# Last row chunk of the MLP down projection: the K order of its first products and the handling of its final column block

A Trainium2 kernel in Tile, reviewed for correctness before it was run.

## The reference

~~~python
import math
import jax, jax.numpy as jnp
from jax import lax
import numpy as np
D_MODEL = 1024
BATCH = 1
SEQ = 512
DEPTH = 2
HEAD_DIM = 64
N_SLOTS = D_MODEL // HEAD_DIM
SB_HEADS = N_SLOTS // 2
SB_WIDTH = SB_HEADS * HEAD_DIM
DIFF_HEADS = N_SLOTS // 4
DIFF_VDIM = 2 * HEAD_DIM
DIFF_WIDTH = DIFF_HEADS * DIFF_VDIM
DIFF_QK_WIDTH = DIFF_HEADS * 2 * HEAD_DIM
EVEN_IN = 3 * SB_WIDTH + 2 * DIFF_QK_WIDTH + DIFF_WIDTH
DIL_HEADS = N_SLOTS
ODD_IN = 3 * DIL_HEADS * HEAD_DIM
DIL_BRANCHES = ((128, 1), (512, 4), (2048, 16))
W_MAX = 2048
Q_BLOCK = 128
NUM_BUCKETS = 32
MAX_DISTANCE = 128
D_FF = 4 * D_MODEL
PLE_DIM = 256
N_EVEN = (DEPTH + 1) // 2
N_ODD = DEPTH // 2
NORM_EPS = 1e-6
SUBLN_EPS = 1e-5
NEG = -1e30
kernel_name = "hybrid_stickbreak_diff_dilated_trunk"
def rmsnorm(x, g, eps=NORM_EPS):
    x32 = x.astype(jnp.float32)
    y = x32 * lax.rsqrt(jnp.mean(x32 * x32, axis=-1, keepdims=True) + eps) * g.astype(jnp.float32)
    return y.astype(x.dtype)
def t5_bucket(dist):
    n = jnp.maximum(dist, 0)
    max_exact = NUM_BUCKETS // 2
    nf = jnp.maximum(n, 1).astype(jnp.float32)
    large = max_exact + (jnp.log(nf / max_exact) / math.log(MAX_DISTANCE / max_exact)
                         * (NUM_BUCKETS - max_exact)).astype(jnp.int32)
    large = jnp.minimum(large, NUM_BUCKETS - 1)
    return jnp.where(n < max_exact, n, large)
def even_mixer(h, w_in, w_out, lq1, lk1, lq2, lk2, subln_g, t5_table, layer_idx):
    B, S, _ = h.shape
    f32 = jnp.float32
    proj = h @ w_in
    cuts = np.cumsum([SB_WIDTH, SB_WIDTH, SB_WIDTH, DIFF_QK_WIDTH, DIFF_QK_WIDTH]).tolist()
    qa, ka, va, qb, kb, vb = jnp.split(proj, cuts, axis=-1)
    qa = qa.reshape(B, S, SB_HEADS, HEAD_DIM).astype(f32)
    ka = ka.reshape(B, S, SB_HEADS, HEAD_DIM).astype(f32)
    va = va.reshape(B, S, SB_HEADS, HEAD_DIM).astype(f32)
    qb = qb.reshape(B, S, DIFF_HEADS, 2, HEAD_DIM).astype(f32)
    kb = kb.reshape(B, S, DIFF_HEADS, 2, HEAD_DIM).astype(f32)
    vb = vb.reshape(B, S, DIFF_HEADS, DIFF_VDIM).astype(f32)
    scale = HEAD_DIM ** -0.5
    lambda_init = 0.8 - 0.6 * math.exp(-0.3 * layer_idx)
    lam = (jnp.exp(jnp.sum(lq1.astype(f32) * lk1.astype(f32)))
           - jnp.exp(jnp.sum(lq2.astype(f32) * lk2.astype(f32))) + lambda_init)
    table = t5_table.astype(f32)
    kpos = jnp.arange(S)
    def block(i):
        t0 = i * Q_BLOCK
        qpos = t0 + jnp.arange(Q_BLOCK)
        rel = qpos[:, None] - kpos[None, :]
        qa_b = lax.dynamic_slice_in_dim(qa, t0, Q_BLOCK, axis=1)
        z = jnp.einsum('bqhd,bkhd->bhqk', qa_b, ka) * scale
        strict = rel > 0
        log_keep = jnp.where(strict, -jax.nn.softplus(z), 0.0)
        later = lax.cumsum(log_keep, axis=3, reverse=True) - log_keep
        w_sb = jnp.where(strict, jnp.exp(jax.nn.log_sigmoid(z) + later), 0.0)
        o_sb = jnp.einsum('bhqk,bkhd->bqhd', w_sb, va)
        qb_b = lax.dynamic_slice_in_dim(qb, t0, Q_BLOCK, axis=1)
        sc = jnp.einsum('bqhmd,bkhmd->bhmqk', qb_b, kb) * scale
        bias = table[t5_bucket(rel)]
        bias = bias[..., SB_HEADS:].reshape(Q_BLOCK, S, DIFF_HEADS, 2).transpose(2, 3, 0, 1)
        sc = jnp.where(rel >= 0, sc + bias, NEG)
        prob = jax.nn.softmax(sc, axis=-1)
        attn = prob[:, :, 0] - lam * prob[:, :, 1]
        o_d = jnp.einsum('bhqk,bkhd->bqhd', attn, vb)
        o_d = rmsnorm(o_d, subln_g, SUBLN_EPS) * (1.0 - lambda_init)
        return jnp.concatenate([o_sb.reshape(B, Q_BLOCK, SB_WIDTH),
                                o_d.reshape(B, Q_BLOCK, DIFF_WIDTH)], axis=-1)
    o = lax.map(block, jnp.arange(S // Q_BLOCK))
    o = o.transpose(1, 0, 2, 3).reshape(B, S, SB_WIDTH + DIFF_WIDTH).astype(h.dtype)
    return o @ w_out
def odd_mixer(h, w_in, w_out, t5_table):
    B, S, _ = h.shape
    f32 = jnp.float32
    q, k, v = jnp.split(h @ w_in, 3, axis=-1)
    q = q.reshape(B, S, DIL_HEADS, HEAD_DIM).astype(f32)
    k = k.reshape(B, S, DIL_HEADS, HEAD_DIM).astype(f32)
    v = v.reshape(B, S, DIL_HEADS, HEAD_DIM).astype(f32)
    pad = ((0, 0), (W_MAX, 0), (0, 0), (0, 0))
    kp = jnp.pad(k, pad)
    vp = jnp.pad(v, pad)
    scale = HEAD_DIM ** -0.5
    table = t5_table.astype(f32)
    def block(i):
        t0 = i * Q_BLOCK
        q_b = lax.dynamic_slice_in_dim(q, t0, Q_BLOCK, axis=1)
        outs, lses = [], []
        for (w, r) in DIL_BRANCHES:
            L = w + Q_BLOCK
            nq, nk = Q_BLOCK // r, L // r
            k_s = lax.dynamic_slice_in_dim(kp, t0 + W_MAX - w, L, axis=1).reshape(B, nk, r, DIL_HEADS, HEAD_DIM)
            v_s = lax.dynamic_slice_in_dim(vp, t0 + W_MAX - w, L, axis=1).reshape(B, nk, r, DIL_HEADS, HEAD_DIM)
            q_s = q_b.reshape(B, nq, r, DIL_HEADS, HEAD_DIM)
            sc = jnp.einsum('bqchd,bkchd->bhcqk', q_s, k_s) * scale
            dist = w + (jnp.arange(nq)[:, None] - jnp.arange(nk)[None, :]) * r
            keypos = t0 - w + jnp.arange(nk)[None, :] * r + jnp.arange(r)[:, None]
            valid = ((dist >= 0) & (dist <= w))[None] & (keypos >= 0)[:, None, :]
            bias = table[t5_bucket(dist)].transpose(2, 0, 1)[:, None]
            sc = jnp.where(valid, sc + bias, NEG)
            lse = jax.nn.logsumexp(sc, axis=-1, keepdims=True)
            pr = jnp.exp(sc - lse)
            o = jnp.einsum('bhcqk,bkchd->bqchd', pr, v_s).reshape(B, Q_BLOCK, DIL_HEADS, HEAD_DIM)
            lse = lse[..., 0].transpose(0, 3, 2, 1).reshape(B, Q_BLOCK, DIL_HEADS)
            outs.append(o)
            lses.append(lse)
        wts = jax.nn.softmax(jnp.stack(lses, axis=0), axis=0)
        o = jnp.sum(wts[..., None] * jnp.stack(outs, axis=0), axis=0)
        return o.reshape(B, Q_BLOCK, DIL_HEADS * HEAD_DIM)
    o = lax.map(block, jnp.arange(S // Q_BLOCK))
    o = o.transpose(1, 0, 2, 3).reshape(B, S, DIL_HEADS * HEAD_DIM).astype(h.dtype)
    return o @ w_out
def setup_inputs(seed: int = 0) -> dict:
    key = jax.random.key(seed)
    ks = jax.random.split(key, 24)
    nrm = jax.random.normal
    f32 = jnp.float32
    D = D_MODEL
    return {
        "x": nrm(ks[0], (BATCH, SEQ, D), f32),
        "p": nrm(ks[1], (DEPTH, BATCH, SEQ, PLE_DIM), f32),
        "t5_table": 0.5 * nrm(ks[2], (NUM_BUCKETS, N_SLOTS), f32),
        "w_in_even": nrm(ks[3], (N_EVEN, D, EVEN_IN), f32) * D ** -0.5,
        "w_out_even": nrm(ks[4], (N_EVEN, SB_WIDTH + DIFF_WIDTH, D), f32) * (SB_WIDTH + DIFF_WIDTH) ** -0.5,
        "lambda_q1": 0.1 * nrm(ks[5], (N_EVEN, HEAD_DIM), f32),
        "lambda_k1": 0.1 * nrm(ks[6], (N_EVEN, HEAD_DIM), f32),
        "lambda_q2": 0.1 * nrm(ks[7], (N_EVEN, HEAD_DIM), f32),
        "lambda_k2": 0.1 * nrm(ks[8], (N_EVEN, HEAD_DIM), f32),
        "subln_g": 1.0 + 0.02 * nrm(ks[9], (N_EVEN, DIFF_VDIM), f32),
        "w_in_odd": nrm(ks[10], (N_ODD, D, ODD_IN), f32) * D ** -0.5,
        "w_out_odd": nrm(ks[11], (N_ODD, DIL_HEADS * HEAD_DIM, D), f32) * (DIL_HEADS * HEAD_DIM) ** -0.5,
        "norm_mix_g": 1.0 + 0.02 * nrm(ks[12], (DEPTH, D), f32),
        "norm_mlp_g": 1.0 + 0.02 * nrm(ks[13], (DEPTH, D), f32),
        "w_mlp_up": nrm(ks[14], (DEPTH, D, D_FF), f32) * D ** -0.5,
        "w_mlp_down": nrm(ks[15], (DEPTH, D_FF, D), f32) * D_FF ** -0.5,
        "norm_ple_g": 1.0 + 0.02 * nrm(ks[16], (DEPTH, D), f32),
        "w_ple_gate": nrm(ks[17], (DEPTH, D, D), f32) * D ** -0.5,
        "w_ple_proj": nrm(ks[18], (DEPTH, PLE_DIM, D), f32) * PLE_DIM ** -0.5,
        "final_norm_g": 1.0 + 0.02 * nrm(ks[19], (D,), f32),
    }
def reference(x, p, t5_table, w_in_even, w_out_even, lambda_q1, lambda_k1, lambda_q2, lambda_k2,
              subln_g, w_in_odd, w_out_odd, norm_mix_g, norm_mlp_g, w_mlp_up, w_mlp_down,
              norm_ple_g, w_ple_gate, w_ple_proj, final_norm_g):
    h = x
    for i in range(DEPTH):
        hn = rmsnorm(h, norm_mix_g[i])
        if i % 2 == 0:
            e = i // 2
            h = h + even_mixer(hn, w_in_even[e], w_out_even[e], lambda_q1[e], lambda_k1[e],
                               lambda_q2[e], lambda_k2[e], subln_g[e], t5_table, i)
        else:
            o = i // 2
            h = h + odd_mixer(hn, w_in_odd[o], w_out_odd[o], t5_table)
        hn = rmsnorm(h, norm_mlp_g[i])
        u = jnp.square(jax.nn.relu(hn @ w_mlp_up[i]))
        h = h + u @ w_mlp_down[i]
        gate = jax.nn.sigmoid(rmsnorm(h, norm_ple_g[i]) @ w_ple_gate[i])
        h = h + (p[i] @ w_ple_proj[i]) * gate
    return rmsnorm(h, final_norm_g)
_drawn_inputs = setup_inputs
def setup_inputs(seed=0):
    import zlib
    import numpy as np
    out = dict(_drawn_inputs(seed))
    spreads = {}
    factors = {'lambda_q1': 8.0,
     'lambda_k2': 2.956,
     'subln_g': 5.209,
     'norm_mix_g': 2.82,
     'norm_mlp_g': 2.744,
     'norm_ple_g': 8.0,
     'final_norm_g': 2.841}
    for name, (base, spread) in spreads.items():
        noise = np.random.default_rng([zlib.crc32(name.encode()), seed]).standard_normal(out[name].shape)
        drawn = base * np.exp(spread * noise) if base else spread * noise
        out[name] = __import__('jax').numpy.asarray(drawn.astype(out[name].dtype))
    for name, factor in factors.items():
        out[name] = (out[name] * factor).astype(out[name].dtype)
    return out
~~~

## The kernel before

This version deadlocked:

~~~text
DeadlockException: Deadlock detected!
Tile tp_1070_6157 (needed by I-6162, InstMatmult from kernel.py::211) is waiting for a slot of tag 'tp' of pool 'psum' (bufs=2); all of that tag's slots are held by tp_1068_6107, tp_1069_6108.
Tile raw_1184_6770 (needed by I-6771, InstDMACopy from kernel.py::90) is waiting for a slot of tag 'raw' of pool 'wpool' (bufs=2); all of that tag's slots are held by raw_1151_6534, raw_1174_6644.
Tile wh_1154_6540 (needed by I-6542, InstActivation from kernel.py::97) is waiting for a slot of tag 'wh' of pool 'wpool' (bufs=3); all of that tag's slots are held by wh_1145_6476, wh_1147_6480, wh_1152_6536.
If the tiles on a line above must be live at the same time, raise bufs= for their tag or give some of them another tag.
  line 929, in kernel: with _tile.TileContext(nc) as tc:
~~~

Parts that the change does not touch are left out, as marked.

~~~python
import math
from contextlib import ExitStack
from itertools import chain
import numpy as np
import concourse.bass as bass
import concourse.tile as tile
from concourse import mybir
from concourse.masks import make_identity
from concourse._compat import with_exitstack
F32 = mybir.dt.float32
F32R = mybir.dt.float32r
I32 = mybir.dt.int32
AF = mybir.ActivationFunctionType
ALU = mybir.AluOpType
AX = mybir.AxisListType
P = 128
D = 1024
S = 512
KT = D // P
QT = S // P
HD = 64
FF = 4 * D
PLE = 256
DEPTH = 2
NORM_EPS = 1e-6
SUBLN_EPS = 1e-5
LAMBDA_INIT = 0.8 - 0.6 * math.exp(-0.3 * 0)
BIG = 1e30
UL = 640
WARM = 10
PVLAG = 2
GROUPS = ((2, 3, 0, 1), (0, 1, 2, 3))
# ... lines 33 to 57 left out
):
# ... lines 59 to 63 left out
    cpool = ctx.enter_context(tc.tile_pool(name="cpool", bufs=1))
    dpool = ctx.enter_context(tc.tile_pool(name="dpool", bufs=1, space=bass.MemoryType.DRAM))
    wpool = ctx.enter_context(tc.tile_pool(name="wpool", bufs=2))
    apool = ctx.enter_context(tc.tile_pool(name="apool", bufs=8))
    spool = ctx.enter_context(tc.tile_pool(name="spool", bufs=8))
    psum = ctx.enter_context(tc.tile_pool(name="psum", bufs=2, space=bass.MemoryType.PSUM))
    def const(shape, name, dtype=F32):
        return cpool.tile(shape, dtype, tag=name, name=name)
    T_BUFS = {"e": 5, "tmp": 1, "tmp2": 3}
    mix = []
    def t2k(tag, pool=None, dtype=F32):
        return (pool or (mix[0] if tag in ("tmp", "tmp2") else spool)).tile([P, S], dtype, tag=tag, name=nm(tag), bufs=T_BUFS.get(tag, 2))
    def col(name="c"):
        return spool.tile([P, 1], F32, tag="col", name=nm(name), bufs=24)
    PS_BUFS = {"mm": 2, "sc": 2, "tp": 2, "pv": 2}
    def ps(tag):
        return psum.tile([P, S], F32, tag=tag, name=nm(tag), bufs=PS_BUFS[tag])
# ... lines 81 to 87 left out
    def wload(src):
        raw = wpool.tile([P, src.shape[-1]], F32, tag="raw", name=nm("raw"), bufs=2)
        nc.sync.dma_start(raw, src)
        return raw
    def wsplit(raw, i, nk, n, pool=None):
        bufs = 3 if pool is None else 4
        hi = (pool or wpool).tile([P, nk, n], F32R, tag="wh", name=nm("wh"), bufs=bufs)
        lo = (pool or wpool).tile([P, nk, n], F32R, tag="wl", name=nm("wl"), bufs=bufs)
# ... lines 96 to 114 left out
    def lin(acc, wh, wl, ahl, k0, nk, start=True, stop=True):
        for k in range(nk):
            ah, al = ahl[k0 + k]
            mm3(acc, wh[:, k], wl[:, k], ah, al, start and k == 0, stop and k == nk - 1)
    def lin_units(accs, ws, ahl, k0, nk, outer):
        pairs = [(i, k) for k in range(nk) for i in range(len(accs))] if outer else \
# ... lines 121 to 128 left out
    LEAD = 8.0
    def interleave(units, total, steps):
        spent, at = -LEAD, 0
        for cost in units:
            spent += cost
            while at < len(steps) and at * (total - LEAD) < spent * len(steps):
                steps[at]()
                at += 1
# ... lines 137 to 139 left out
    def split_tile(src, scale=None, bufs=8):
        hi = apool.tile([P, S], F32R, tag="hi", name=nm("hi"), bufs=bufs)
        lo = apool.tile([P, S], F32R, tag="lo", name=nm("lo"), bufs=bufs)
# ... lines 143 to 182 left out
    def order(later, earlier):
        tc.add_manual_dep(
# ... lines 185 to 187 left out
    class Norm:
        def __init__(self, kind, layer):
            self.kind, self.layer, self.hl, self.acc = kind, layer, {}, None
        def done(self, k, stats=True, dma=None):
            self.hl[k] = split_tile(h[k], gcol(self.kind, self.layer, k))
            if stats:
                self.stats(k, dma=dma)
        def stats(self, k, after=(), dma=None):
            sq = dma if dma is not None and self.acc is not None else t2k("e" if self.acc else "rstd")
            act = nc.scalar.activation(sq, h[k], AF.Square)
            for a in after:
# ... lines 199 to 226 left out
    def tok_cols(rstd):
# ... lines 228 to 230 left out
        rc = spool.tile([P, QT], F32, tag="rcol", name=nm("rcol"), bufs=2)
# ... lines 232 to 245 left out
    raw0 = wpool.tile([P, 2 * KT * P], F32, tag="raw", name=nm("raw"), bufs=2)
    raw0v = raw0.rearrange("p (i k c) -> p i k c", i=2, k=KT)
    src0 = w_in[0, 0].rearrange("p (i k c) -> p i k c", i=2, k=KT)
    blk0 = [tuple(wpool.tile([P, KT, P], F32R, tag=t, name=nm(t), bufs=3) for t in ("wh", "wl")) for _ in range(2)]
# ... lines 250 to 255 left out
    for k in range(KT):
        norm.done(k, stats=False)
        if k in chunks:
            for i, (hi, lo) in enumerate(blk0):
# ... lines 260 to 262 left out
    urow = dpool.tile([2, 16, UL], F32, tag="urow", name="urow")
    def prepare():
        a, b, c, d = (mix[0].tile([P, S], F32, tag="bias", name=nm("prep"), bufs=4) for _ in range(4))
# ... lines 266 to 289 left out
    pjd = dpool.tile([DEPTH, KT, P, S], F32, tag="pjd", name="pjd")
    def ple_units(layer):
        raw = wpool.tile([P, 2 * KT * P], F32, tag="raw", name=nm("raw"), bufs=2)
# ... lines 293 to 295 left out
        for c in range(2):
            wh, wl = wsplit(raw, c, 2, 512)
            for i in range(4):
# ... lines 299 to 306 left out
                t = mix[0].tile([P, S], F32, tag="bias", name=nm("pjt"), bufs=4) if i % 2 else t2k("tmp2")
                nc.scalar.activation(t, acc, AF.Copy)
                nc.sync.dma_start(pjd[layer, 4 * c + i], t)
    KLB = 2
    kl_i = [0]
    def mixer(layer, norm, nxt):
        st = ExitStack()
        mpool = st.enter_context(tc.tile_pool(name=f"mpool{layer}", bufs=2))
        mix[:] = [mpool]
        klz = [[mpool.tile([P, S], F32R, tag=f"klz{s}{x}", name=nm("klz"), bufs=1) for x in range(KLB)]
# ... lines 317 to 320 left out
        NSLOT = 13
        pth = [mpool.tile([P, NSLOT, P], F32R, tag=f"pth{i}", name=nm("pth"), bufs=1) for i in range(2)]
        ptl = [mpool.tile([P, NSLOT, P], F32R, tag=f"ptl{i}", name=nm("ptl"), bufs=1) for i in range(2)]
# ... lines 324 to 339 left out
        oT = [mpool.tile([P, S], F32, tag=f"o{k}", name=nm("o"), bufs=1) for k in range(KT)]
        def project(g, cur):
# ... lines 342 to 344 left out
            v = mpool.tile([P, QT, 512], F32R, tag="v", name=nm("v"), bufs=2)
            def values():
# ... lines 347 to 349 left out
                for half in range(2):
                    wh, wl = wsplit(raw, half, 4, 256)
                    if half and "rcol" not in stat:
                        stat["rcol"] = tok_cols(stat["rstd"])
                    for t in range(QT):
                        for k in range(4):
                            ah, al = ahl[4 * half + k]
                            tk = slice(t * P, (t + 1) * P)
                            mm3(accs[t], ah[:, tk], al[:, tk], wh[:, k], wl[:, k],
                                half == 0 and k == 0 and t % 2 == 0, half == 1 and k == 3 and t % 2 == 1)
                            yield 1.0
                        if half == 1 and t % 2 == 1:
                            evacuate_values(t - 1, accs[t - 1])
                            evacuate_values(t, accs[t])
# ... lines 364 to 375 left out
            def queries_keys():
                qscale = -0.5 * HD ** -0.5 if kind == "sb" else 0.5 * HD ** -0.5
                qk, waiting = [], []
                for isq in (True, False):
                    src = next_block()
                    lo_eng[0] = nc.vector if start else nc.gpsimd
                    blk = blk0 if isq and start and not layer else block(src, KT, P)
                    lo_eng[0] = nc.gpsimd
                    accs = [ps(lead_in.pop(0)) if start else ps("mm") for _ in range(2)]
                    if start and isq:
                        yield from lin_units(accs, blk, ahl, 0, KT, True)
                        waiting = accs
                        continue
                    if start and not layer:
                        prepare()
                    for i, acc in enumerate(accs):
# ... lines 392 to 398 left out
            def evacuate(isq, i, acc, qk, qscale):
# ... lines 400 to 403 left out
                if isq:
                    qq = []
                    for a, b in ((lower, upper), (upper, lower)):
                        q = mpool.tile([P, S], F32R, tag="qq", name=nm("qq"), bufs=5)
# ... lines 408 to 411 left out
                else:
                    for s, (a, b) in enumerate(((lower, upper), (upper, lower))):
                        kl = klz[s][kl_i[0] % KLB]
                        kh = mpool.tile([P, S], F32R, tag="kh", name=nm("kh"), bufs=5)
# ... lines 416 to 437 left out
        def load_bias(slot):
            bt = mpool.tile([P, S], F32, tag="bias", name=nm("bias"), bufs=4)
# ... lines 440 to 475 left out
        def attend(g, kind, v, heads):
            LAG = 3
# ... lines 478 to 481 left out
            def weights(x, i, evict):
                n = P * (i + 1)
                if kind == "diff":
# ... lines 485 to 487 left out
                    s, r = (spool.tile([P, 2], F32, tag="cols", name=nm("cols"), bufs=12) for _ in range(2))
# ... lines 489 to 503 left out
                    nc.vector.tensor_scalar(e[:, 0:n], e[:, 0:n], r, None, op0=ALU.mult)
                    return e
                evict()
                sp = scores(heads[x], i, masked=True)
                e = t2k("e")
                kp = t2k("e")
                nc.scalar.activation(e[:, 0:n], sp[:, 0:n], AF.Sigmoid)
                sg = nc.scalar.activation(kp[:, 0:n], sp[:, 0:n], AF.Sigmoid, scale=-1.0)
                sig_tail[:] = [sg.ins]
                kr = kp[:, 0:n][:, ::-1]
                nc.vector.tensor_tensor_scan(kr, kr, kr, 1.0, op0=ALU.mult, op1=ALU.bypass)
                nc.vector.tensor_tensor(e[:, 0:n - 1], e[:, 0:n - 1], kp[:, 1:n], op=ALU.mult)
                return e
            def combine(x):
                hi, lo = pth[pts[x]], ptl[pts[x]]
                if kind == "diff":
                    vh = lambda j: v[:, j, P * x:P * x + P]
                    vl = lambda j: v[:, j, 256 + P * x:256 + P * x + P]
                    op = pv([(vh, hi), (vh, lo), (vl, hi)])
                    o = oT[2 * g + x]
                    nc.scalar.activation(o, op, AF.Copy)
                    return
                vs = lambda j: v[:, j, P * x:P * x + P]
                op = pv([(vs, hi), (vs, lo)])
                a = slice(64 * (x % 2), 64 * (x % 2) + 64)
                b = slice(64 - 64 * (x % 2), 128 - 64 * (x % 2))
                o = oT[2 * g + x // 2]
                nc.scalar.activation(o[a], op[b], AF.Copy)
                nc.vector.tensor_tensor(o[a], op[a], o[a], op=ALU.add)
            def subnorm(x):
                o = oT[2 * g + x]
                hi, rs, lo = t2k("tmp2", dtype=F32R), t2k("tmp2"), t2k("tmp2", dtype=F32R)
                nc.scalar.activation(rs, o, AF.Square)
                nc.scalar.activation(hi, rs, AF.Copy)
                nc.vector.tensor_tensor(lo, rs, hi.bitcast(F32), op=ALU.subtract)
                mp = ps("pv")
                nc.tensor.matmul(mp, ones_r, hi, start=True, stop=False)
                nc.tensor.matmul(mp, ones_r, lo, start=False, stop=True)
                rsqrt(rs, t2k("tmp2"), mp, SUBLN_EPS, eps_s, scale=float(D // P))
                nc.vector.scalar_tensor_tensor(o, o, gsub, rs, op0=ALU.mult, op1=ALU.mult)
            def step(n):
                m = n - LAG
                evict = lambda: None
                if 0 <= m < QT * nh:
                    tp = transpose(ready.pop(m), m % QT)
                    evict = lambda: transposed(tp, m % QT, pts[m // QT])
                if n < QT * nh:
                    ready[n] = weights(n // QT, n % QT, evict)
                else:
                    evict()
                m = n - LAG - PVLAG
                if m >= 0 and m % QT == QT - 1 and m // QT < nh:
                    combine(m // QT)
                m -= 2
                if kind == "diff" and m >= 0 and m % QT == QT - 1 and m // QT < nh:
                    subnorm(m // QT)
            return [(lambda n=n: step(n)) for n in range(QT * nh + LAG + PVLAG + 2 * (kind == "diff"))]
        groups = GROUPS[layer]
        tiles = [2 * g + d for g in groups for d in range(2)]
        ohl = []
        def spread(units, every):
            for x, cost in enumerate(units):
                if x % every == 0 and len(ohl) < 6:
                    ohl.append(split_tile(oT[tiles[len(ohl)]]))
                yield cost
        def out_first():
            for c in range(4):
                blk = block(w_outa[layer, c], 6, P)
                accs = [ps("mm") for _ in range(2)]
                for k, i in [(k, i) for k in range(6) for i in range(2)] if c == 0 else \
                        [(k, i) for i in range(2) for k in range(6)]:
                    if k == len(ohl):
                        ohl.append(split_tile(oT[tiles[k]]))
                    mm3(accs[i], blk[i][0][:, k], blk[i][1][:, k], *ohl[k], k == 0, k == 5)
                    yield 2.0
                    if k == 5:
                        nc.vector.tensor_tensor(h[2 * c + i], h[2 * c + i], accs[i], op=ALU.add)
        cur = []
        run(project(groups[0], cur))
        for n, g in enumerate(groups[1:]):
            steps = attend(*cur)
            cur = []
            if layer == 0 and n == 2:
                interleave(chain(ple_units(0), project(g, cur)), 132.0, steps)
            else:
                interleave(project(g, cur), 100.0, steps)
        if layer == 0:
            interleave(chain(spread(ple_units(1), 2), out_first()), 100.0, attend(*cur))
        else:
            interleave(out_first(), 72.0, attend(*cur))
        ohl += [split_tile(oT[k]) for k in tiles[6:8]]
        for c, (wh, wl) in enumerate(block(w_outb[layer], 2, 512)):
            for i in range(4):
                acc = ps_wide()
                cs = slice(i * P, (i + 1) * P)
                lin(acc, wh[:, :, cs], wl[:, :, cs], ohl, 6, 2)
                nc.vector.tensor_tensor(h[4 * c + i], h[4 * c + i], acc, op=ALU.add)
                nxt.done(4 * c + i)
        st.close()
    HW = S // 2
    T1, B11, T3, B21, B22, T2, T4 = range(7)
    def mlp(layer, fpool, norm, nxt):
        ahl = norm.parts()
        rstd = []
        NCH = 4
        sides = [[fpool.tile([P, S], F32, tag=f"side{x}{c}", name=nm("side"), bufs=1) for x in range(2)] for c in range(4)]
        hidden, spare, b12, low = {}, [], [], []
        def up(ch, c):
            blk = block(w_up[layer, 4 * ch + c], KT, P)
            accs = [ps_wide() for _ in range(2)]
            run(lin_units(accs, blk, ahl, 0, KT, ch == 0 and c == 0))
            if not rstd:
                rstd.append(norm.finish(use_tables(sig_tail) if layer == 0 else None))
            u = fpool.tile([P, 7, HW], F32, tag="u", name=nm("u"), bufs=1)
            uh = fpool.tile([P, 7, HW], F32R, tag="uh", name=nm("uh"), bufs=5)
            ul = fpool.tile([P, 7, HW], F32R, tag="ul", name=nm("ul"), bufs=5)
            for i, acc in enumerate(accs):
                ui = u[:, B11 + 2 * i:B11 + 2 * i + 2].rearrange("p a c -> p (a c)")
                nc.vector.scalar_tensor_tensor(ui, acc, 0.0, rstd[0], op0=ALU.max, op1=ALU.mult)
                nc.scalar.activation(ui, ui, AF.Square, scale=0.5)
            nc.vector.tensor_tensor(
                u[:, T1:T3 + 1:2], u[:, B11:B22 + 1:3], u[:, T3:T3 + 1].to_broadcast([P, 2, HW]), op=ALU.subtract)
            nc.vector.scalar_tensor_tensor(
                u[:, T2], u[:, T1], -1.0, u[:, B22], op0=ALU.mult, op1=ALU.subtract)
            nc.vector.scalar_tensor_tensor(
                u[:, T4], u[:, T2], -1.0, u[:, B21], op0=ALU.mult, op1=ALU.subtract)
            nc.scalar.activation(uh, u, AF.Copy)
            nc.vector.tensor_tensor(ul, u, uh.bitcast(F32), op=ALU.subtract)
            hidden[ch, c] = (uh, ul)
        def down(ch, c):
            src = w_down[layer, 4 * ch + c]
            raw = wload(src)
            rv = raw.rearrange("p (s k c) -> p s (k c)", s=4, k=4)
            A12, A22, A21, A11 = range(4)
            last = ch == NCH - 1
            s13 = fpool.tile([P, 2, S], F32, tag="s13", name=nm("s13"), bufs=1)
            s24 = fpool.tile([P, 2, S], F32, tag="s24", name=nm("s24"), bufs=1)
            if last:
                sv = src.rearrange("p (s c) -> p s c", s=4)
                for x in range(2):
                    nc.sync.dma_start(s13[:, x], sv[:, A21])
                nc.gpsimd.dma_start(s13, sv[:, A22:A11 + 1:2], accum_op=ALU.add)
            else:
                nc.vector.tensor_tensor(s13[:, 0], rv[:, A21], rv[:, A22], op=ALU.add)
                nc.vector.tensor_tensor(s13[:, 1], rv[:, A21], rv[:, A11], op=ALU.add)
            nc.vector.tensor_tensor(s24[:, 0], s13[:, 0], rv[:, A11], op=ALU.add)
            nc.vector.tensor_tensor(s24[:, 1], s24[:, 0], rv[:, A12], op=ALU.add)
            def split(src):
                n = src.shape[1]
                if n == 2:
                    hi, lo = (wpool.tile([P, 2, 4, P], F32R, tag=t, name=nm(t), bufs=3) for t in ("wh", "wl"))
                else:
                    hi, lo = (t2k("e", dtype=F32R).rearrange("p (s k c) -> p s k c", s=1, k=4) for _ in range(2))
                src = src.rearrange("p s (k c) -> p s k c", k=4)
                nc.scalar.activation(hi, src, AF.Copy)
                low[:] = [nc.vector.tensor_tensor(lo, src, hi.bitcast(F32), op=ALU.subtract).ins]
                return hi, lo
            us = [hidden[ch, k] for k in range(4)]
            banks = [ps_wide() for _ in range(4)]
            def product(bank, half, w, x, t, start, stop, ks=range(4)):
                wh, wl = w
                acc = banks[bank][:, half * HW:half * HW + HW]
                for k in ks:
                    uh, ul = us[k]
                    mm3(acc, wh[:, x, k], wl[:, x, k], uh[:, t], ul[:, t], start and k == 0, stop and k == 3)
            if last:
                stage = [fpool.tile([P, 7 * HW], F32, tag="u", name=nm("u"), bufs=1), 0]
            def collect(dst, src, sign=1.0):
                t = stage[0][:, stage[1]:stage[1] + src.shape[-1]]
                stage[1] += src.shape[-1]
                nc.scalar.activation(t, src, AF.Copy, scale=sign)
                nc.gpsimd.dma_start(dst, t, accum_op=ALU.add)
            def total(x, bank):
                if ch == 0:
                    nc.scalar.activation(sides[c][x], banks[bank], AF.Copy)
                elif not last:
                    nc.vector.tensor_tensor(sides[c][x], sides[c][x], banks[bank], op=ALU.add)
                else:
                    collect(sides[c][x], banks[bank])
            w13, w24, w11 = split(s13), split(s24), split(rv[:, A11:A11 + 1])
            for ks in (range(4),):
                product(0, 0, w13, 0, T1, True, False, ks)
                product(0, 1, w24, 0, T2, False, True, ks)
                product(1, 0, w13, 1, T3, True, False, ks)
                product(1, 1, w11, 0, B11, False, True, ks)
            total(0, 0)
            total(1, 1)
            product(2, 1, w24, 1, B22, True, False)
            w = split(rv[:, A12:A22 + 1])
            product(2, 0, w, 0, B21, False, True)
            nc.vector.tensor_tensor(h[2 * c], h[2 * c], banks[2], op=ALU.add)
            product(3, 0, w, 1, T4, True, True)
            nc.vector.tensor_tensor(h[2 * c + 1][:, 0:HW], h[2 * c + 1][:, 0:HW], banks[3][:, 0:HW], op=ALU.subtract)
            if last and c:
                finished(c - 1)
        def down_last(c):
            blk = block(w_down[layer, 4 * (NCH - 1) + c], KT, P)
            low.clear()
            finished(c - 1)
            for i, (wh, wl) in enumerate(blk):
                acc = ps_wide()
                for m in range(4):
                    uh, ul = hidden[NCH - 1, m]
                    bh, bl = b12[m]
                    for r, rows in enumerate((((acc[:, 0:HW], uh[:, B11], ul[:, B11]), (acc[:, HW:S], bh, bl)),
                                              ((acc, *(x[:, B21:B22 + 1].rearrange("p a c -> p (a c)") for x in (uh, ul))),))):
                        k = 2 * m + r
                        for lh, x in ((wh, 1), (wh, 2), (wl, 1)):
                            for row in rows:
                                nc.tensor.matmul(row[0], lh[:, k], row[x], start=k == 0 and x == 1 and lh is wh and row is rows[0],
                                                 stop=k == KT - 1 and lh is wl)
                nc.vector.tensor_tensor(h[2 * c + i], h[2 * c + i], acc, op=ALU.add)
                nxt.done(2 * c + i)
        def finished(c):
            side_sums(c, low)
            for i in range(2):
                nxt.done(2 * c + i, dma=sides[c][i] if c < 2 else None)
        def side_sums(c, after=()):
            left, right = slice(0, HW), slice(HW, S)
            (s1t1, s2t2), (s3t3, a11b11) = ((x[:, left], x[:, right]) for x in sides[c])
            h11, h12, h21, h22 = (h[2 * c + i][:, x] for i in range(2) for x in (left, right))
            for dst, x, op in ((h11, a11b11, ALU.add), (s2t2, a11b11, ALU.add), (h12, s2t2, ALU.add), (s3t3, s2t2, ALU.add),
                               (h21, s3t3, ALU.subtract), (h12, s1t1, ALU.add), (s3t3, s1t1, ALU.add),
                               (h22, s3t3, ALU.subtract)):
                ins = nc.vector.tensor_tensor(dst, dst, x, op=op).ins
                for a in after:
                    order(ins, a)
        for c in range(4):
            up(0, c)
        for ch in range(1, NCH):
            up(ch, 0)
            for c in range(4):
                down(ch - 1, c)
            for c in range(1, 4):
                up(ch, c)
        side_sums(3)
        for c in range(3):
            down(NCH - 1, c)
        finished(2)
        nxt.done(6)
        nxt.done(7)
    def ple_proj(layer, pool):
        pj = []
        for i in range(KT):
            t = pool.tile([P, S], F32, tag=f"pj{i}", name=nm("pj"), bufs=1)
            nc.sync.dma_start(t, pjd[layer, i])
            pj.append(t)
        return pj
    def ple_t(layer, fpool, pj, norm, nxt):
        ahl = norm.parts()
        for c in range(4):
            blk = block(w_gate[layer, c], KT, P)
            accs = [ps_wide() for _ in range(2)]
            run(lin_units(accs, blk, ahl, 0, KT, c == 0))
            if c == 0:
                rstd = norm.finish()
            for i, acc in enumerate(accs):
                k = 2 * c + i
                gt = t2k("gt", fpool)
                nc.vector.tensor_tensor(gt, acc, rstd, op=ALU.mult)
                sg = nc.scalar.activation(gt, gt, AF.Sigmoid, scale=-0.5)
                sig_tail[:] = [sg.ins]
                nc.vector.tensor_tensor(gt, gt, pj[k], op=ALU.mult)
                nc.vector.tensor_tensor(h[k], h[k], gt, op=ALU.add)
                nxt.done(k)
    def ple_final(layer, fpool, pj, norm):
        gb = fpool.tile([P, D], F32, tag="gb", name=nm("gb"), bufs=1)
        nc.sync.dma_start(gb, bass.AP(tensor=final_norm_g.tensor, offset=final_norm_g.offset, ap=[[0, P], [1, D]]))
        ahl = norm.parts()
        hk = []
        for t in range(QT):
            ht = fpool.tile([P, D], F32, tag=f"ht{t}", name=nm("ht"), bufs=1)
            for c in range(2):
                tp = ps("tp")
                for k in range(4):
                    nc.tensor.transpose(tp[:, k * P:(k + 1) * P], h[4 * c + k][:, t * P:(t + 1) * P], ident)
                nc.vector.tensor_copy(ht[:, 512 * c:512 * c + 512], tp)
            hk.append(ht)
        ssq = [fpool.tile([P, 3], F32, tag=f"ssq{t}", name=nm("ssq"), bufs=1) for t in range(QT)]
        done = []
        def finish(t, r, after=()):
            cp = nc.scalar.activation(hk[t][:, 0:512], hk[t][:, 0:512], AF.Copy, scale=r)
            nc.sync.dma_start(out[0, t * P:(t + 1) * P, 0:512], hk[t][:, 0:512])
            sc = nc.vector.scalar_tensor_tensor(
                hk[t][:, 512:1024], hk[t][:, 512:1024], r, gb[:, 512:1024], op0=ALU.mult, op1=ALU.mult)
            if after:
                order(cp.ins, after[0].ins)
                order(sc.ins, after[1].ins)
            nc.sync.dma_start(out[0, t * P:(t + 1) * P, 512:1024], hk[t][:, 512:1024])
        for c in range(2):
            gw = []
            for half in range(2):
                raw = wload(w_gate[layer, 2 * c + half])
                for b in range(2):
                    gw.append(wsplit(raw, b, 2, 512, pool=fpool))
            parts = [[(0, 512)]] * QT if c == 0 else [[(0, 512)]] * (QT - 1) + [[(0, 256), (256, 256)]]
            accs = [[ps_wide() for _ in pt] for pt in parts]
            def contract(t, b, i):
                tk = slice(t * P, (t + 1) * P)
                c0, n = parts[t][i]
                wh, wl = gw[b]
                for k in range(2):
                    ah, al = ahl[2 * b + k]
                    mm3(accs[t][i][:, 0:n], ah[:, tk], al[:, tk], wh[:, k, c0:c0 + n], wl[:, k, c0:c0 + n],
                        b == 0 and k == 0, b == 3 and k == 1)
            if c == 0:
                for b in range(4):
                    for t in range(QT):
                        contract(t, b, 0)
                    if b == 1:
                        rcol = tok_cols(norm.finish())
            for t in range(QT):
                last = c == 1 and t == QT - 1
                for i, (c0, n) in enumerate(parts[t]):
                    if c == 1:
                        for b in range(4):
                            contract(t, b, i)
                    gt = t2k("gt", fpool)[:, 0:n]
                    hs = hk[t][:, 512 * c + c0:512 * c + c0 + n]
                    sg = nc.scalar.activation(gt, accs[t][i][:, 0:n], AF.Sigmoid, scale=rcol[:, t:t + 1])
                    nc.vector.tensor_tensor(gt, gt, pj[4 * c + t][:, c0:c0 + n], op=ALU.mult)
                    ad = nc.vector.tensor_tensor(hs, hs, gt, op=ALU.add)
                    nc.scalar.activation(gt, hs, AF.Square, accum_out=ssq[t][:, c + i:c + i + 1])
                if c == 0:
                    nc.gpsimd.tensor_tensor(hk[t][:, 0:512], hk[t][:, 0:512], gb[:, 0:512], op=ALU.mult)
                    continue
                m, r, w = (spool.tile([P, 1], F32, tag="fin", name=nm("fin"), bufs=6) for _ in range(3))
                sq = ssq[t]
                nc.vector.tensor_tensor(m, sq[:, 0:1], sq[:, 1:2], op=ALU.add)
                nc.vector.tensor_scalar(m, m, 1.0 / D, NORM_EPS, op0=ALU.mult, op1=ALU.add)
                if last:
                    tables = use_tables([sg.ins])
                    ln = nc.scalar.activation(r, sq[:, 2:3], AF.Ln, scale=1.0 / D, bias=m)
                    order(ln.ins, tables)
                    ex = nc.scalar.activation(r, r, AF.Exp, scale=-0.5)
                    nc.vector.scalar_tensor_tensor(m, sq[:, 2:3], 1.0 / D, m, op0=ALU.mult, op1=ALU.add)
                    newton(r, m, w)
                else:
                    rsqrt_cols(r, m, w)
                done.append((t, r))
                if t < QT - 2:
                    finish(*done.pop())
        for t, r in done[::-1]:
            finish(t, r, () if t == QT - 1 else (ex, ad))
    sig_tail = []
    for layer in range(DEPTH):
        n_mlp, n_ple, n_next = Norm(1, layer), Norm(2, layer), Norm(0, layer + 1)
        mixer(layer, norm, n_mlp)
        lo_eng[0] = nc.vector
        with tc.tile_pool(name=f"fpool{layer}", bufs=1) as fpool:
            mlp(layer, fpool, n_mlp, n_ple)
        with tc.tile_pool(name=f"gpool{layer}", bufs=1) as gpool:
            pj = ple_proj(layer, gpool)
            if layer < DEPTH - 1:
                ple_t(layer, gpool, pj, n_ple, n_next)
            else:
                ple_final(layer, gpool, pj, n_ple)
        norm = n_next
        lo_eng[0] = nc.gpsimd
def _pack(w, rows, c0, n, subs, split_rows=False):
    t = np.stack([w[r * P:(r + 1) * P, c0:c0 + n] for r in rows], axis=1)
    if split_rows:
        t = t.reshape(P, subs, len(rows) // subs, n)
    else:
        t = t.reshape(P, len(rows), subs, n // subs).transpose(0, 2, 1, 3)
    return t.reshape(P, -1)
def _pack4(w, r0, c0):
    t = w[r0 * P:(r0 + 8) * P, c0:c0 + 2 * P].reshape(4, 2, P, 2, P)
    return np.stack([t[:, j, :, i].transpose(1, 0, 2) for i, j in ((0, 1), (1, 1), (1, 0), (0, 0))], axis=1).reshape(P, -1)
def _feeds(a):
    tiles = [[2 * g + d for g in gs for d in range(2)] for gs in GROUPS]
    all8 = range(KT)
    w_in = []
    for layer, w in enumerate((a["w_in_even"][0], a["w_in_odd"][0])):
        blocks = []
        for j, g in enumerate(GROUPS[layer]):
            if layer:
                q, k, v = 256 * g, D + 256 * g, 2 * D + 256 * g
            elif g < 2:
                q, k, v = 256 * g, 512 + 256 * g, 1024 + 256 * g
            else:
                q, k, v = 1536 + 256 * (g - 2), 2048 + 256 * (g - 2), 2560 + 256 * (g - 2)
            qk = [_pack(w, all8, c, 256, 2) for c in (q, k)]
            vv = [_pack(w, all8, v, 256, 2, True)]
            blocks += vv + qk if j else qk + vv
        w_in.append(blocks)
    w_out = (a["w_out_even"][0], a["w_out_odd"][0])
    up, down, gate, proj = (a[n] for n in ("w_mlp_up", "w_mlp_down", "w_ple_gate", "w_ple_proj"))
    layers = range(DEPTH)
    gs = [a[n].reshape(DEPTH * KT, P) for n in ("norm_mix_g", "norm_mlp_g", "norm_ple_g")] + [a["subln_g"]]
    onehot, offs = _consts()
    feeds = {
        "xT": a["x"][0].T.reshape(KT, P, S),
        "pT": a["p"][:, 0].transpose(0, 2, 1).reshape(DEPTH, 2, P, S),
        "gvec": np.concatenate(gs, axis=0).T,
        "t5_table": a["t5_table"],
        "lambdas": np.concatenate([a[n] for n in ("lambda_q1", "lambda_q2", "lambda_k1", "lambda_k2")], axis=0),
        "w_in": np.array(w_in),
        "w_outa": np.array([[_pack(w_out[l], tiles[l][:6], 256 * c, 256, 2) for c in range(4)] for l in layers]),
        "w_outb": np.array([_pack(w_out[l], tiles[l][6:], 0, D, 2) for l in layers]),
        "w_up": np.array([[_pack(up[l], all8, 256 * c, 256, 2) for c in range(16)] for l in layers]),
        "w_down": np.array([[_pack(down[l], range(8 * ch, 8 * ch + 8), 256 * c, 256, 2) if (ch, c) == (3, 3) else
                             _pack4(down[l], 8 * ch, 256 * c) for ch in range(4) for c in range(4)] for l in layers]),
        "w_gate": np.array([[_pack(gate[0], all8, 256 * c, 256, 2) for c in range(4)],
                            [_pack(gate[1], range(4 * hf, 4 * hf + 4), 512 * c, 512, 2, True)
                             for c in range(2) for hf in range(2)]]),
        "w_proj": np.array([_pack(proj[l], range(2), 0, D, 2) for l in layers]),
        "final_norm_g": a["final_norm_g"],
        "onehot": onehot,
        "offs": offs,
    }
    return {n: np.ascontiguousarray(v) for n, v in feeds.items()}
_OUTS = [((1, S, D), "float32")]
def kernel(**inputs):
    import concourse.bacc as _bacc
    import concourse.tile as _tile
    from concourse.bass_utils import run_bass_kernel_spmd as _run
    nc = _bacc.Bacc("TRN2", target_bir_lowering=False, num_devices=1)
    arrays, args = {}, []
    for name, a in _feeds({n: np.asarray(v) for n, v in inputs.items()}).items():
        arrays[f"in_{name}_dram"] = a
        args.append(nc.dram_tensor(f"in_{name}_dram", a.shape, mybir.dt.from_np(a.dtype), kind="ExternalInput").ap())
    for i, (shape, dtype) in enumerate(_OUTS):
        dt = mybir.dt.from_np(np.dtype(dtype))
        args.append(nc.dram_tensor(f"out_{i}_dram", shape, dt, kind="ExternalOutput").ap())
# ... lines 929 to 933 left out
~~~

## The change

The MLP down projection is a Winograd-style two-by-two product, run per row chunk `ch` and column block `c`. The change lets the first block of the last chunk start on hidden parts 0 to 2 and take part 3 in a second pass, so the tensor engine need not wait for the newest hidden tile. The final block (3, 3) now goes through the same `down` routine as the others and is closed by `finished(3)`, so all four column blocks are computed and handed to the next norm.

~~~diff
--- before.py
+++ after.py
@@ -680,9 +680,9 @@
                     nc.vector.tensor_tensor(sides[c][x], sides[c][x], banks[bank], op=ALU.add)
                 else:
                     collect(sides[c][x], banks[bank])
             w13, w24, w11 = split(s13), split(s24), split(rv[:, A11:A11 + 1])
-            for ks in (range(4),):
+            for ks in ((0, 1, 2), (3,)) if last and c == 0 else (range(4),):
                 product(0, 0, w13, 0, T1, True, False, ks)
                 product(0, 1, w24, 0, T2, False, True, ks)
                 product(1, 0, w13, 1, T3, True, False, ks)
                 product(1, 1, w11, 0, B11, False, True, ks)
@@ -738,11 +738,10 @@
                 up(ch, c)
         side_sums(3)
         for c in range(3):
             down(NCH - 1, c)
-        finished(2)
-        nxt.done(6)
-        nxt.done(7)
+        down(3,3)
+        finished(3)
     def ple_proj(layer, pool):
         pj = []
         for i in range(KT):
             t = pool.tile([P, S], F32, tag=f"pj{i}", name=nm("pj"), bufs=1)
~~~

## The check

The check is the build for the chip, then a run in the instruction-level simulator with its race detector on. The run must end, and the outputs must be finite and agree with the reference within bounds. The ways it can end:

A. it passes
B. a data race: two accesses to the same memory (SBUF, PSUM or DRAM) that nothing orders, a PSUM bank conflict among them
C. a semaphore race: a wait that different increments can meet, or an increment or clear that is not ordered with a wait and can change what the wait sees
D. deadlock or hang: instructions wait on each other for ever, whether the build finds the cycle, the simulator stops, or the run times out
E. NaN or inf turns up in an output or on the way
F. wrong values: finite, but they differ from the reference by more than the check allows
G. a read of memory that was never written or still holds another tile's data, or an access out of bounds
H. the build refuses the kernel: no space, an operand or instruction that the hardware rules do not allow, or a check of the builder such as low-precision accumulation
I. the chip stops the program with an error

## The review, before the run

**Earlier deadlock.** The report names tiles `tp_1068_6107` and `tp_1069_6108`, then `tp_1070_6157`. The 48 ids between them are the 2 × 8 × 3 matmuls of one `lin_units` call. This matches layer 0's `ple_t` at c = 0, where both `accs` sit in tag `tp`. `norm.finish()` then wants a third `tp` slot, and the accumulators cannot be released without `rstd`.

`ps_wide` is not shown, but it evidently rotates the four tags in pairs. Calls before `ple_t` were 8 (output projection) + 16·2 (`up`) + 15·4 (`down`) = 100, which is 4 mod 8. `down(3,3)` adds four, giving 104, which is 0 mod 8, so the accumulators land two tags away from `tp`.

Layer 0's `up(0, 0)` sits at the same phase and was not in the report. Layer 0's `ple_t` and layer 1 add 8 + 8 + 96, so layer 1's `up(0, 0)` and `ple_final` keep that phase. The four c = 0 banks of `ple_final` also avoid `tp`. The `raw` and `wh` lines of the report look like layer 1's first blocks queued behind the stall.

**Other slots.**
- `down(3,3)` itself takes one `raw`, three `wh`/`wl`, two `e`, one `u` stage, and `s13` and `s24`, like `down(3, 2)`; the `finished(2)` it calls takes two more `e`. Each is released by its own sums, splits, products or DMAs.
- `hi`/`lo` (8 each) are free, because every `up(3, *)` precedes the first `finished`.
- The `order` edges from `low` point at a subtraction issued earlier in the same block, so they form no cycle.
- No new tag and no larger tile is added.

**K split.** `((0, 1, 2), (3,))` keeps `start and k == 0` and `stop and k == 3`. Bank 0's left half opens with start. The right half never sets it and overwrites, because the bits of the whole bank were cleared (the Trainium skill, PSUM page). In the second pass k = 3 accumulates in all four halves. Each term is added once, so this is safe.

**Ordering.** `collect` copies PSUM to `stage`, then a gpsimd DMA accumulates into `sides[c][x]`. `side_sums` reads that tile on the vector engine. All of these are tracked tiles. The stage needs 1024 of 1792 columns. All `sides` tiles are written at `ch == 0`, so nothing is read unwritten.

**Layout of block (3, 3).** This is the least trustworthy place. `_feeds` still uses `_pack(...)` `if (ch, c) == (3, 3)`, with order (column half, row block 0..7, column). `down` reads `"p (s k c)"` with s = A12, A22, A21, A11 as `_pack4` writes them, where row block is 2m + j.
- A12 should hold row blocks 25, 27, 29, 31 of the first column half. It receives 24, 25, 26, 27.
- A22 should hold blocks 25, 27, 29, 31 of the second half. It receives 28 to 31 of the first half.
- A21 receives 24 to 27 instead of 24, 26, 28, 30.
- A11 receives the second half instead of the first.

The hidden operands `us[k]` still carry blocks 2k and 2k + 1. The products therefore pair weights with the wrong hidden rows. The shape is 2048 columns either way, so nothing refuses it.

**Side sums for c = 3.** `side_sums(3)` still runs before the last-chunk loop. It adds the sums of chunks 0 to 2 into `h[6]` and `h[7]` and rewrites `s2t2` and `s3t3` in place. `down(3,3)` then accumulates its new parts onto those rewritten tiles, and `finished(3)` calls `side_sums(3, low)` again. The old `a11b11` reaches `h11` twice, and the other quadrants repeat old partial sums too.

Either fault changes `h[6]` and `h[7]`, 256 of 1024 features, by amounts of the size of the MLP output. It happens in both layers and spreads through the norms and projections. `down_last`, which matches the `_pack` layout and does not use `sides[3]`, is not called. The values stay finite: no division or new exponential is involved.

Chances: A 2%, B 2%, C 1%, D 12%, E 2%, F 78%, G 1%, H 1%, I 1%.

Forecast: F.

## The result

The version gave wrong values.

~~~text
output 0 (1, 512, 1024): relative error 7.705e-01 (under 2e-2 is asked for); farthest at (0, 228, 908): 16.4429874420166 for -2.607299566268921
~~~

## The repair

A later version passed the same check. Against the failing version:

~~~diff
--- before.py
+++ after.py
@@ -601,32 +601,43 @@
                 nxt.done(4 * c + i)
         st.close()
     HW = S // 2
     T1, B11, T3, B21, B22, T2, T4 = range(7)
     def mlp(layer, fpool, norm, nxt):
         ahl = norm.parts()
         rstd = []
         NCH = 4
         sides = [[fpool.tile([P, S], F32, tag=f"side{x}{c}", name=nm("side"), bufs=1) for x in range(2)] for c in range(4)]
-        hidden, spare, b12, low = {}, [], [], []
+        hidden, spare, stages, b12, low = {}, [], [], [], []
         def up(ch, c):
             blk = block(w_up[layer, 4 * ch + c], KT, P)
             accs = [ps_wide() for _ in range(2)]
             run(lin_units(accs, blk, ahl, 0, KT, ch == 0 and c == 0))
             if not rstd:
                 rstd.append(norm.finish(use_tables(sig_tail) if layer == 0 else None))
             u = fpool.tile([P, 7, HW], F32, tag="u", name=nm("u"), bufs=1)
+            if ch == NCH - 1:
+                if c == 0:
+                    b12.append((fpool.tile([P, HW], F32R, tag="b12", name=nm("b12"), bufs=1), masks))
+                else:
+                    if c == 1:
+                        spare.append(fpool.tile([P, 7, HW], F32R, tag="uh", name=nm("spare"), bufs=5))
+                    b12.append((spare[0][:, 2 * c - 2], spare[0][:, 2 * c - 1]))
             uh = fpool.tile([P, 7, HW], F32R, tag="uh", name=nm("uh"), bufs=5)
             ul = fpool.tile([P, 7, HW], F32R, tag="ul", name=nm("ul"), bufs=5)
             for i, acc in enumerate(accs):
                 ui = u[:, B11 + 2 * i:B11 + 2 * i + 2].rearrange("p a c -> p (a c)")
                 nc.vector.scalar_tensor_tensor(ui, acc, 0.0, rstd[0], op0=ALU.max, op1=ALU.mult)
                 nc.scalar.activation(ui, ui, AF.Square, scale=0.5)
+            if ch == NCH - 1:
+                hi, lo = b12[c]
+                nc.scalar.activation(hi, u[:, T3], AF.Copy)
+                nc.vector.tensor_tensor(lo, u[:, T3], hi.bitcast(F32), op=ALU.subtract)
             nc.vector.tensor_tensor(
                 u[:, T1:T3 + 1:2], u[:, B11:B22 + 1:3], u[:, T3:T3 + 1].to_broadcast([P, 2, HW]), op=ALU.subtract)
             nc.vector.scalar_tensor_tensor(
                 u[:, T2], u[:, T1], -1.0, u[:, B22], op0=ALU.mult, op1=ALU.subtract)
             nc.vector.scalar_tensor_tensor(
                 u[:, T4], u[:, T2], -1.0, u[:, B21], op0=ALU.mult, op1=ALU.subtract)
             nc.scalar.activation(uh, u, AF.Copy)
             nc.vector.tensor_tensor(ul, u, uh.bitcast(F32), op=ALU.subtract)
             hidden[ch, c] = (uh, ul)
@@ -661,19 +672,21 @@
             us = [hidden[ch, k] for k in range(4)]
             banks = [ps_wide() for _ in range(4)]
             def product(bank, half, w, x, t, start, stop, ks=range(4)):
                 wh, wl = w
                 acc = banks[bank][:, half * HW:half * HW + HW]
                 for k in ks:
                     uh, ul = us[k]
                     mm3(acc, wh[:, x, k], wl[:, x, k], uh[:, t], ul[:, t], start and k == 0, stop and k == 3)
             if last:
-                stage = [fpool.tile([P, 7 * HW], F32, tag="u", name=nm("u"), bufs=1), 0]
+                if c < 2:
+                    stages.append(fpool.tile([P, 7 * HW], F32, tag=("ul", "u")[c], name=nm("stage"), bufs=(5, 1)[c]))
+                stage = [stages[c % 2], 0]
             def collect(dst, src, sign=1.0):
                 t = stage[0][:, stage[1]:stage[1] + src.shape[-1]]
                 stage[1] += src.shape[-1]
                 nc.scalar.activation(t, src, AF.Copy, scale=sign)
                 nc.gpsimd.dma_start(dst, t, accum_op=ALU.add)
             def total(x, bank):
                 if ch == 0:
                     nc.scalar.activation(sides[c][x], banks[bank], AF.Copy)
                 elif not last:
@@ -733,20 +746,20 @@
         for ch in range(1, NCH):
             up(ch, 0)
             for c in range(4):
                 down(ch - 1, c)
             for c in range(1, 4):
                 up(ch, c)
         side_sums(3)
         for c in range(3):
             down(NCH - 1, c)
-        down(3,3)
-        finished(3)
+        down_last(3)
+        wide_i[0] = 0
     def ple_proj(layer, pool):
         pj = []
         for i in range(KT):
             t = pool.tile([P, S], F32, tag=f"pj{i}", name=nm("pj"), bufs=1)
             nc.sync.dma_start(t, pjd[layer, i])
             pj.append(t)
         return pj
     def ple_t(layer, fpool, pj, norm, nxt):
         ahl = norm.parts()
~~~

## Which parts matter

Each of these was run through the same check:

- the repair without its part at lines 670 to 670 (from `stage = [fpool.tile([P, 7 * HW], F32, tag="u", name=nm("u"), bufs=1), `) of the failing version: passed the check
- only the part of the repair at lines 624 to 624 (from `nc.vector.tensor_tensor(`) of the failing version: was refused by the build ("IndexError: list index out of range /   line 933, in kernel: trunk(tc, *args) /   line 857, in trunk: mlp(layer, fpool, n_mlp, n_ple)")
- only the part of the repair at lines 742 to 743 (from `down(3,3)`) of the failing version: was refused by the build ("IndexError: list index out of range /   line 929, in kernel: trunk(tc, *args) /   line 853, in trunk: mlp(layer, fpool, n_mlp, n_ple)")
- the repair without its part at lines 618 to 618 (from `uh = fpool.tile([P, 7, HW], F32R, tag="uh", name=nm("uh"), bufs=5)`) of the failing version: was refused by the build ("IndexError: list index out of range /   line 935, in kernel: trunk(tc, *args) /   line 859, in trunk: mlp(layer, fpool, n_mlp, n_ple)")
- the repair without its part at lines 624 to 624 (from `nc.vector.tensor_tensor(`) of the failing version: was refused by the build ("  line 937, in kernel: with _tile.TileContext(nc) as tc:")
- only the part of the repair at lines 610 to 610 (from `hidden, spare, b12, low = {}, [], [], []`) of the failing version: gave wrong values, as before

## Why

**The fault.** The faulty new lines are `down(3,3)` and `finished(3)`. They send the last column block of the last row chunk through a routine that fits neither its packed weights nor its side tiles. Two independent errors follow.

**Layout.** `_feeds` packs this one block with `_pack(...)` `if (ch, c) == (3, 3)`, as two column halves, each with row blocks 24 to 31 in order. `down` views the row as `"p (s k c) -> p s (k c)"` with `A12, A22, A21, A11`, the order of `_pack4`.

| Slice | Should hold | Holds |
|---|---|---|
| A12 | first half, 25, 27, 29, 31 | first half, 24 to 27 |
| A22 | second half, 25, 27, 29, 31 | first half, 28 to 31 |
| A21 | second half, 24, 26, 28, 30 | second half, 24 to 27 |
| A11 | first half, 24, 26, 28, 30 | second half, 28 to 31 |

`us[k]` still carries hidden blocks 2k and 2k + 1. Both packings give 2048 columns, so nothing objects.

**Side sums counted twice.** `side_sums(3)` runs before the last chunk's `down` calls, adds the side sums of chunks 0 to 2 into `h[6]` and `h[7]`, and rewrites `s2t2` and `s3t3` in place. `down(3,3)` accumulates onto those tiles, and `finished(3)` sums them again. Write a, s1, s2, s3 for the old sums and v = s2 + a. The second pass then leaves these excesses:

- h11 gains a.
- h12 gains v + s1 + a.
- h21 loses s3 + 2v + s1 + a.
- h22 loses s3 + 2v + 2·s1 + a.

The farthest error, token 228 and feature 908, lies in `h[7]` (features 896 to 1023), left half, which is h21. That agrees, but it does not separate the two errors, and layer 0's damage spreads through the norms and projections.

**The repair.** `down_last(3)` removes both errors. It reads the block in `_pack` order (`lh[:, k]` with k = 2m + r, against B11/B12 for r = 0 and B21/B22 for r = 1). It adds straight into `h`, so `side_sums(3)` counts once.

It needs the untransformed B12, which the subtraction into `u[:, T1:T3 + 1:2]` overwrites. The `b12` allocation and the copy of `u[:, T3]` inserted before that subtraction supply it. The runs agree: the call alone, or the repair without the allocation, fails with `IndexError: list index out of range`, and the repair without the copy is refused by the build. This is a cure.

The new `stage` handling is not needed: the repair passes without it. The list declaration alone changes nothing. The split `((0, 1, 2), (3,))` survives unchanged in the passing version, so it is innocent.

**Not settled.** No run separates the layout error from the double sum. `wide_i[0] = 0` was only tested together with the call; it resets a counter whose definition is left out, presumably the bank rotation. The refusal without the copy shows no cause; unwritten `b12` tiles are the likely one. Keeping `down(3,3)`, packing (3, 3) with `_pack4` and dropping the early `side_sums(3)` would remove both errors on paper (not run).

## On a chip

It would give the same kind of wrong result on a chip: the weights are packed in the wrong order for the reader, and the side tiles are summed twice in a well-ordered program. This rests on the code alone; no timing, checker rule or chip limit is involved.

## The review in hindsight

The forecast was right and both causes were named. The deciding step was to compare the producer of the block with its reader: "`_feeds` still uses `_pack(...)` `if (ch, c) == (3, 3)`", against the slice order in `down`, worked out row block by row block.

The second step was to count the calls of `side_sums(3)` and to notice that it rewrites its tiles in place. The review also saw that `down_last` matches the layout and is never called, which is the repair's direction. It did not mention that `b12` is never filled, so that calling `down_last(3)` alone could not have worked; `b12[m]` against the empty list shows that before any run.

It judged the K split safe, and the passing version keeps it. Its account of how the new call moves the bank rotation away from the old deadlock is an inference from lines left out; that the version ran to its end agrees with it but does not prove it.

## What to carry to other kernels

When a special-cased block is rerouted through the general routine, compare its packing on the host with the slice order that routine reads, index by index; equal sizes hide a mismatch. When a finishing step rewrites its accumulators in place, count its calls over the whole program and check that nothing accumulates into them afterwards. When reviving an unused routine, check that every list and tile it reads is filled: here the bare call ended in an IndexError.
